# A change to a kernel

A Trainium2 kernel in Tile. Each change is traced through the code before it is run; then its result is given, and at the end why.

## The inputs

From the reference program:

~~~python
D_MODEL = 2048
BATCH = 1
SEQ = 512
DEPTH = 1
D_MIX = D_MODEL
D_CONV = D_MIX // 2
CONV_WIDTH = 3
N_HEADS = 8
HEAD_DIM = 128
D_ATTN = N_HEADS * HEAD_DIM
N_KV_HEADS = 2
GQA_GROUP = N_HEADS // N_KV_HEADS
D_KV = N_KV_HEADS * HEAD_DIM
N_BRANCH = 3
CMP_LEN = 32
CMP_STRIDE = 16
CMP_HIDDEN = 256
SLC_LEN = 64
N_SLC = 16
WINDOW = 512
Q_BLOCK = 128
ROPE_THETA = 10000.0
D_FF = 4 * D_MODEL
EPS = 1e-6
FORCE_BONUS = 1e4
D_IN = 3 * D_CONV + D_ATTN + 2 * N_BRANCH * D_KV + N_BRANCH * N_HEADS
kernel_name = "hybrid_shortconv_nsa_adaln_block"
_drawn_inputs = setup_inputs
def setup_inputs(seed: int = 0) -> dict:
    key = jax.random.key(seed)
    ks = jax.random.split(key, 24)
    f32 = jnp.float32
    def nrm(k, shape, s):
        return jax.random.normal(k, shape, f32) * s
    L = DEPTH
    return {
        "x": nrm(ks[0], (BATCH, SEQ, D_MODEL), 1.0),
        "c": nrm(ks[1], (BATCH, D_MODEL), 1.0),
        "w_ada": nrm(ks[2], (L, D_MODEL, 6 * D_MODEL), 0.5 * D_MODEL ** -0.5),
        "b_ada": nrm(ks[3], (L, 6 * D_MODEL), 0.02),
        "norm1_g": 1.0 + nrm(ks[4], (L, D_MODEL), 0.02),
        "w_in": nrm(ks[5], (L, D_MODEL, D_IN), D_MODEL ** -0.5),
        "conv_w": nrm(ks[6], (L, CONV_WIDTH, D_CONV), CONV_WIDTH ** -0.5),
        "conv_b": nrm(ks[7], (L, D_CONV), 0.02),
        "cmp_pe_k": nrm(ks[8], (L, CMP_LEN, HEAD_DIM), 0.1),
        "cmp_pe_v": nrm(ks[9], (L, CMP_LEN, HEAD_DIM), 0.1),
        "cmp_w1_k": nrm(ks[10], (L, CMP_LEN * HEAD_DIM, CMP_HIDDEN), (CMP_LEN * HEAD_DIM) ** -0.5),
        "cmp_w2_k": nrm(ks[11], (L, CMP_HIDDEN, HEAD_DIM), CMP_HIDDEN ** -0.5),
        "cmp_w1_v": nrm(ks[12], (L, CMP_LEN * HEAD_DIM, CMP_HIDDEN), (CMP_LEN * HEAD_DIM) ** -0.5),
        "cmp_w2_v": nrm(ks[13], (L, CMP_HIDDEN, HEAD_DIM), CMP_HIDDEN ** -0.5),
        "gnorm_conv_g": 1.0 + nrm(ks[14], (L, D_CONV), 0.02),
        "gnorm_attn_g": 1.0 + nrm(ks[15], (L, D_ATTN), 0.02),
        "w_out": nrm(ks[16], (L, D_MIX, D_MODEL), D_MIX ** -0.5),
        "norm2_g": 1.0 + nrm(ks[17], (L, D_MODEL), 0.02),
        "w_ff1": nrm(ks[18], (L, D_MODEL, D_FF), D_MODEL ** -0.5),
        "w_ff2": nrm(ks[19], (L, D_FF, D_MODEL), D_FF ** -0.5),
        "normf_g": 1.0 + nrm(ks[20], (D_MODEL,), 0.02),
    }
def setup_inputs(seed=0):
    import zlib
    import numpy as np
    out = dict(_drawn_inputs(seed))
    spreads = {}
    factors = {'norm1_g': 7.133,
     'conv_b': 191.53,
     'cmp_pe_k': 8.0,
     'cmp_pe_v': 13.234,
     'gnorm_conv_g': 112.316,
     'gnorm_attn_g': 109.901,
     'norm2_g': 18.091,
     'normf_g': 24.011}
    for name, (base, spread) in spreads.items():
        noise = np.random.default_rng([zlib.crc32(name.encode()), seed]).standard_normal(out[name].shape)
        drawn = base * np.exp(spread * noise) if base else spread * noise
        out[name] = __import__('jax').numpy.asarray(drawn.astype(out[name].dtype))
    for name, factor in factors.items():
        out[name] = (out[name] * factor).astype(out[name].dtype)
    return out
~~~

## The kernel

This version passes the check below. Parts that the changes do not touch are left out, as marked.

~~~python
import math
from contextlib import ExitStack
import concourse.bass as bass
import concourse.tile as tile
from concourse import mybir
from concourse._compat import with_exitstack
F32 = mybir.dt.float32
F32R = mybir.dt.float32r
BF16 = mybir.dt.bfloat16
AF = mybir.ActivationFunctionType
OP = mybir.AluOpType
AX = mybir.AxisListType
P = 128
T = 512
D = 2048
NK = D // P
HD = 128
NG = 2
NR = 4
NQ = T // P
NCMP = (T - 32) // 16 + 1
EPS = 1e-6
NEG = -1e30
SCALE = HD ** -0.5
BLOB = 1072
SLOT = 1032
NMAIN = 29
NSIDE = 7
PACE_B1 = [1, 1, 1, 2, 1, 1, 1, 2]
PACE_A2 = [1, 1, 1, 2, 1, 0, 0, 0]
PACE_B2 = [1, 1, 1, 1, 1, 1, 1, 1]
V_BADA, V_N1, V_CW, V_CB, V_GC, V_GA, V_N2, V_NF, V_END = 0, 96, 112, 136, 144, 152, 160, 176, 192
C_COS, C_SIN, C_ID, C_MASK, C_CMASK, C_ROW, C_END = 0, 512, 1024, 1152, 1280, 1408, 1409
M_SH1, M_SC1, M_G1, M_SH2, M_SC2, M_G2 = range(6)
@with_exitstack
def hybrid_layer(ctx: ExitStack, tc: tile.TileContext, a, out):
    nc = tc.nc
    PSUM = bass.MemoryType.PSUM
    consts = ctx.enter_context(tc.tile_pool(name="consts", bufs=1))
    small = ctx.enter_context(tc.tile_pool(name="small", bufs=4))
    mainp = ctx.enter_context(tc.tile_pool(name="mainp", bufs=NMAIN))
    dram = ctx.enter_context(tc.tile_pool(name="dram", bufs=1, space=bass.MemoryType.DRAM))
    front = ExitStack()
    attc = front.enter_context(tc.tile_pool(name="attc", bufs=1))
    stage = front.enter_context(tc.tile_pool(name="stage", bufs=2))
    def slot(dtype=F32, name="m"):
        return mainp.tile([P, SLOT], dtype, name=name, tag="m")
    def pair(dtype=F32, name="m"):
        return slot(dtype, name)[:, :2 * T].rearrange("p (a b) -> p a b", a=2)
    def temp(shape=(P, T), dtype=F32, name="t"):
        return small.tile(list(shape), dtype, name=name, tag="t", bufs=5)
    def accum(name="sacc"):
        return small.tile([P, T], F32, name=name, tag="acc2k", bufs=2)
    def load(src, cols=1024):
        raw = stage.tile([P, BLOB], F32, name="raw", bufs=3)
        nc.sync.dma_start(out=raw[:, :cols], in_=src)
        return raw
    def weights(src, cols=1024, spare=False):
        raw = load(src, cols)
        if spare:
            wh, wl = slot(F32R, name="swh"), slot(F32R, name="swl")
        else:
            wh = stage.tile([P, BLOB], F32R, name="wh")
            wl = stage.tile([P, BLOB], F32R, name="wl")
        nc.scalar.activation(wh[:, :cols], raw[:, :cols], AF.Copy)
        nc.vector.tensor_tensor(out=wl[:, :cols], in0=raw[:, :cols], in1=wh[:, :cols].bitcast(F32),
                                op=OP.subtract)
        return wh, wl
    def split(dst, src):
        nc.scalar.activation(dst[:, 0], src, AF.Copy)
        nc.vector.tensor_tensor(out=dst[:, 1], in0=src, in1=dst[:, 0].bitcast(F32), op=OP.subtract)
    def mm3(ps, lh, ll, rh, rl, start, stop, more=False):
        nc.tensor.matmul(ps, lh, rh, start=start, stop=False, skip_group_check=more)
        nc.tensor.matmul(ps, lh, rl, start=False, stop=False, skip_group_check=more)
        nc.tensor.matmul(ps, ll, rh, start=False, stop=stop, skip_group_check=more)
    cs = [pair(name="cs") for _ in range(2)]
    for i in range(2):
        src = a["c"][:, i * 1024:(i + 1) * 1024]
        nc.sync.dma_start(out=cs[i].rearrange("p a b -> p (a b)"),
                          in_=bass.AP(tensor=src.tensor, offset=src.offset, ap=[[0, P], [1, 1024]]))
    vec = consts.tile([P, V_END], F32, name="vec")
    nc.sync.dma_start(out=vec, in_=a["vec"][:, :V_END])
    xs = []
    for i in range(NK // 2):
        x2 = pair(name="x2")
        nc.sync.dma_start(out=x2, in_=a["xt"][i])
        xs.append(x2)
    ident = consts.tile([P, P], F32, name="ident")
    nc.sync.dma_start(out=ident, in_=a["cst"][:, C_ID:C_MASK])
    cst = attc.tile([P, C_END - C_MASK], F32, name="cst")
    nc.sync.dma_start(out=cst, in_=a["cst"][:, C_MASK:])
    cmask = cst[:, C_CMASK - C_MASK:C_ROW - C_MASK].rearrange("p (b n) -> p b n", b=NQ)
    rowv = cst[:, C_ROW - C_MASK:]
    ident_r = attc.tile([P, P], F32R, name="ident_r")
    mask_r = attc.tile([P, P], F32R, name="mask_r")
    rot = pair(name="rot")
    cos, sin = rot[:, 0], rot[:, 1]
    ones = consts.tile([P, P], F32, name="ones")
    nc.vector.memset(ones, 1.0)
    eps = consts.tile([P, 1], F32, name="eps")
    nc.vector.memset(eps, EPS)
    mod = consts.tile([P, 96], F32, name="mod")
    aff = consts.tile([P, 2 * NK], F32, name="aff")
    for i in range(2):
        th = pair(name="th")
        nc.scalar.activation(th, cs[i], AF.Tanh, scale=0.5)
        nc.vector.tensor_scalar(th, th, 1.0, 0.5, op0=OP.add, op1=OP.mult)
        nc.vector.tensor_tensor(out=cs[i], in0=cs[i], in1=th, op=OP.mult)
    nc.scalar.activation(small.tile([P, 1], F32, name="junk"), eps, AF.Sqrt)
    def ada(n, early=False):
        acc = small.tile([P, 2], F32, name="acc")
        for i in range(2):
            if early:
                w = slot(name="wa")[:, :1024]
                nc.sync.dma_start(out=w, in_=a["w_ada"][2 * n + i])
            else:
                w = load(a["w_ada"][2 * n + i])[:, :1024]
            scr = temp([P, 1024], BF16, name="scr")
            nc.vector.scalar_tensor_tensor(out=scr, in0=w, scalar=1.0,
                                           in1=cs[i].rearrange("p a b -> p (a b)"),
                                           op0=OP.mult, op1=OP.mult, accum_out=acc[:, i:i + 1])
        nc.vector.scalar_tensor_tensor(out=mod[:, n:n + 1], in0=acc[:, 0:1], scalar=acc[:, 1:2],
                                       in1=vec[:, V_BADA + n:V_BADA + n + 1], op0=OP.add, op1=OP.add)
    def col(which, k):
        return mod[:, which * NK + k:which * NK + k + 1]
    def row_norm(bank, square, width, dst, t0=0, t1=NQ):
        total = bank()
        for t in range(t0, t1):
            nc.tensor.matmul(total[:, t:t + 1], square[:, t * P:(t + 1) * P], ones[:, 0:1],
                             start=True, stop=True)
        row_bcast(bank, total[:, t0:t1], width, dst[:, t0 * P:t1 * P])
    def row_bcast(bank, total, width, dst):
        n = total.shape[-1]
        rs = small.tile([P, NQ], F32, name="rs")[:, :n]
        nc.scalar.activation(rs, total, AF.Sqrt, scale=1.0 / width, bias=eps)
        nc.vector.reciprocal(rs, rs)
        dg = temp([P, NQ, P], name="dg")[:, :n]
        nc.vector.tensor_tensor(out=dg, in0=ident[:, None, :].to_broadcast([P, n, P]),
                                in1=rs[:, :, None].to_broadcast([P, n, P]), op=OP.mult)
        ps = bank()
        nc.tensor.matmul(ps[:, :n * P], ones, dg.rearrange("p a b -> p (a b)"), start=True, stop=True)
        nc.scalar.activation(dst, ps[:, :n * P], AF.Copy)
    def modulated(dst, x, k, which, sh):
        t = temp(name="tmod")[:, :x.shape[-1]]
        nc.scalar.activation(t, x, AF.Identity, scale=aff[:, which * NK + k:which * NK + k + 1],
                             bias=col(sh, k))
        split(dst, t)
    def scale_col(which, k, sc, g):
        nc.vector.scalar_tensor_tensor(out=aff[:, which * NK + k:which * NK + k + 1], in0=col(sc, k),
                                       scalar=1.0, in1=vec[:, g + k:g + k + 1], op0=OP.add, op1=OP.mult)
    proj = ExitStack()
    side = proj.enter_context(tc.tile_pool(name="side", bufs=NSIDE, reuse_waits="tile"))
    psp = proj.enter_context(tc.tile_pool(name="psp", bufs=8, space=PSUM))
    def bank():
        return psp.tile([P, T], F32, name="ps")
    for i in range(NK // 2):
        sq = pair(name="sq2")
        nc.scalar.activation(sq, xs[i], AF.Square)
        if i == 0:
            sx = sq
        else:
            nc.vector.tensor_tensor(out=sx, in0=sx, in1=sq, op=OP.add)
    nc.vector.tensor_tensor(out=sx[:, 0], in0=sx[:, 0], in1=sx[:, 1], op=OP.add)
    rb = accum("rb")
    row_norm(bank, sx[:, 0], D, rb)
    def outer(ps, k, src, first, last, per=8, cut=0):
        wh, wl = weights(src)
        for n in range(per):
            s = slice((cut * per + n) * P, (cut * per + n + 1) * P)
            mm3(ps[n], wh[:, s], wl[:, s], hs[k][:, 0], hs[k][:, 1], first, last)
    hs = []
    part = {}
    todo = [w * NK + k for k in range(8, NK) for w in (M_SC1, M_SH1)]
    todo += [M_G1 * NK + k for k in range(NK)] + [w * NK + k for k in range(NK) for w in (M_SC2, M_SH2)] \
        + [M_G2 * NK + k for k in range(NK)]
    def more_ada(n, early=True):
        for _ in range(min(n, len(todo))):
            ada(todo.pop(0), early)
    for half in range(2):
        for grp in range(2):
            ps = [bank() for _ in range(8)]
            for k in range(8 * half, 8 * half + 8):
                if grp == 0:
                    x = xs[k // 2][:, k % 2]
                    nc.vector.tensor_tensor(out=x, in0=x, in1=rb, op=OP.mult)
                    if half == 0:
                        ada(M_SC1 * NK + k, True)
                        ada(M_SH1 * NK + k, True)
                    else:
                        more_ada(PACE_A2[k - 8], True)
                    scale_col(0, k, M_SC1, V_N1)
                    h = side.tile([P, 2, T], F32R, name="h") if k < NSIDE else pair(F32R, name="h_m")
                    modulated(h, x, k, 0, M_SH1)
                    hs.append(h)
                else:
                    more_ada((PACE_B1 if half == 0 else PACE_B2)[k % 8], True)
                outer(ps, k, a["w_kv"][k] if grp == 0 else a["w_cv"][k], k % 8 == 0, k % 8 == 7)
            for n in range(8):
                if half == 0:
                    if n % 2 == 0:
                        pp = pair(name="part")
                    part[grp, n] = pp[:, n % 2]
                    nc.scalar.activation(part[grp, n], ps[n], AF.Copy)
                else:
                    nc.vector.tensor_tensor(out=part[grp, n], in0=ps[n], in1=part[grp, n], op=OP.add)
        if half == 0:
            nc.scalar.activation(ident_r, ident, AF.Copy)
            nc.scalar.activation(mask_r, cst[:, :C_CMASK - C_MASK], AF.Copy)
            nc.sync.dma_start(out=rot, in_=a["cst"][:, C_COS:C_ID].rearrange("p (a b) -> p a b", a=2))
    def rope(dst, ps):
        t = pair(name="rt")
        nc.vector.tensor_tensor(out=t[:, 0], in0=ps, in1=cos, op=OP.mult)
        nc.vector.tensor_tensor(out=t[0:64, 1], in0=ps[64:128], in1=sin[64:128], op=OP.mult)
        nc.vector.tensor_tensor(out=t[64:128, 1], in0=ps[0:64], in1=sin[0:64], op=OP.mult)
        nc.vector.tensor_tensor(out=dst, in0=t[:, 0], in1=t[:, 1], op=OP.add)
    def rope_split(dst, ps, scale):
        t = temp(name="rs2")
        rope(t, ps)
        nc.scalar.activation(dst[:, 0], t, AF.Copy, scale=scale)
        nc.vector.scalar_tensor_tensor(out=dst[:, 1], in0=t, scalar=scale, in1=dst[:, 0].bitcast(F32),
                                       op0=OP.mult, op1=OP.subtract)
    kc = pair(name="kc")
    vc = [part[0, 2], part[0, 3]]
    for g in range(NG):
        rope(kc[:, g], part[0, g])
    kwin = [pair(F32R, name="kwin") for _ in range(NG)]
    kslc = [attc.tile([P, 2, 32 + T], F32R, name=f"kslc{g}") for g in range(NG)]
    for g in range(NG):
        rope_split(kslc[g][:, :, 32:], part[0, 4 + g], 1.0)
        rope_split(kwin[g], part[0, 6 + g], 1.0)
    background = []
    def tick():
        if background:
            try:
                next(background[0])
            except StopIteration:
                background.pop(0)
    def project(src, tiles):
        ps = bank()
        for half in range(2):
            wh, wl = weights(src(half))
            for j in range(8):
                k = half * 8 + j
                s = slice(j * P, (j + 1) * P)
                mm3(ps, wh[:, s], wl[:, s], tiles[k][:, 0], tiles[k][:, 1], k == 0, k == NK - 1)
            tick()
            more_ada(1)
        return ps
    vcmp = attc.tile([P, NG, 2, P], F32R, name="vcmp")
    cw2 = pair(name="cw2").rearrange("p a b -> p (a b)")[:, :576]
    nc.sync.dma_start(out=cw2, in_=a["vec"][:, V_END:])
    def compress(which, src):
        pe = cw2[:, which * 32:which * 32 + 32]
        w2 = [cw2[:, 64 + (which * 2 + i) * P:64 + (which * 2 + i + 1) * P] for i in range(2)]
# ... lines 255 to 288 left out
        nc.scalar.activation(tt, tt, AF.Tanh, scale=math.sqrt(2.0 / math.pi))
# ... lines 290 to 334 left out
        nc.scalar.activation(z, v, AF.Identity, scale=cw[2], bias=vec[:, V_CB + j:V_CB + j + 1])
# ... lines 336 to 350 left out
    gates = attc.tile([P, NQ, NG, NR, 3], F32, name="gates")
# ... lines 352 to 376 left out
    def head(n):
        q = pair(F32R, name="q")
        rope_split(q, raws[n], SCALE)
        qs.append(q)
    def mixed(j):
        y = ys[j // 2][:, j % 2]
        nc.vector.scalar_tensor_tensor(out=y, in0=y, scalar=vec[:, V_GC + j:V_GC + j + 1], in1=rc,
                                       op0=OP.mult, op1=OP.mult)
        m = pair(F32R, name="mix")
        split(m, y)
        mix.append(m)
    def between():
        for n in range(NR):
            head(n)
            yield
        for j in range(8):
            mixed(j)
            if j % 2:
                yield
# ... lines 396 to 419 left out
    pa = att.enter_context(tc.tile_pool(name="pa", bufs=8, reuse_waits="tile"))
    psw = att.enter_context(tc.tile_pool(name="psw", bufs=2, space=PSUM, reuse_waits="tile"))
    pss = att.enter_context(tc.tile_pool(name="pss", bufs=3, space=PSUM, reuse_waits="tile"))
    pst = att.enter_context(tc.tile_pool(name="pst", bufs=2, space=PSUM, reuse_waits="tile"))
    psv = att.enter_context(tc.tile_pool(name="psv", bufs=1, space=PSUM, reuse_waits="tile"))
    ssq = attc.tile([P, NG, NQ], F32, name="ssq")
    x1 = []
    def out_conv(m):
        if m % 2 == 0:
            x1.append(pair(name="x1"))
            out_conv.x = load(a["xt"][m // 2].rearrange("p a b -> p (a b)"))
        ps = psw.tile([P, T], F32, name="pw")
        wh, wl = weights(a["w_oc"][m])
        for k in range(8):
            s = slice(k * P, (k + 1) * P)
            mm3(ps, wh[:, s], wl[:, s], mix[k][:, 0], mix[k][:, 1], k == 0, k == 7)
        nc.vector.scalar_tensor_tensor(out=x1[m // 2][:, m % 2], in0=ps, scalar=col(M_G1, m),
                                       in1=out_conv.x[:, (m % 2) * T:(m % 2 + 1) * T],
                                       op0=OP.mult, op1=OP.add)
    def attention(g, qb):
        L = (qb + 1) * P
        qc = slice(qb * P, (qb + 1) * P)
        probs = {}
        pcx = attc.tile([P, NR + 3, 32], F32, name="pc", bufs=2)
# ... lines 444 to 446 left out
        for b in (1, 2):
# ... lines 448 to 451 left out
            nm = small.tile([P, NR], F32, name="nm")
            sm = small.tile([P, NR], F32, name="sm")
            cf = small.tile([P, NR], F32, name="cf")
            for r in range(NR):
                q = qs[g * NR + r]
                s = pss.tile([P, T], F32, name="s")
# ... lines 458 to 463 left out
                p = pa.tile([P, T], F32, name="p")
# ... lines 465 to 474 left out
        if L == T:
            s = pss.tile([P, T], F32, name="s")
# ... lines 477 to 482 left out
        nm = small.tile([P, NR], F32, name="nm")
        sm = small.tile([P, NR], F32, name="sm")
        cf = small.tile([P, NR], F32, name="cf")
# ... lines 486 to 496 left out
        pv = psv.tile([P, T], F32, name="pv")
        for b in (1, 2):
            for kb in range(qb + 1):
                pt = pst.tile([P, T], F32, name="pt")
                for r in range(NR):
                    nc.tensor.transpose(pt[:, r * P:(r + 1) * P], probs[b, r][:, kb * P:(kb + 1) * P], ident)
                tt = pa.tile([P, 2, T], F32R, name="tt", bufs=3)
# ... lines 504 to 506 left out
            if b == 1:
                pt = pst.tile([P, T], F32, name="pt")
# ... lines 509 to 511 left out
                tt = pa.tile([P, 2, T], F32R, name="tt", bufs=3)
                split(tt, pt)
                mm3(pv, vcmp[:, g, 0], vcmp[:, g, 1], tt[:, 0], tt[:, 1], False, False)
        sq = temp(name="sq")
# ... lines 516 to 518 left out
        sr = attc.tile([P, P], F32, name="sr")
        nc.vector.tensor_reduce(out=sr, in_=sq.rearrange("p (r t) -> p t r", r=NR), axis=AX.X, op=OP.add)
        st = pst.tile([P, T], F32, name="pt")
# ... lines 522 to 539 left out
    tot = small.tile([P, NQ], F32, name="tot")
    nc.vector.tensor_tensor(out=tot, in0=ssq[:, 0], in1=ssq[:, 1], op=OP.add)
    ra = accum("rc")
    row_bcast(lambda: pst.tile([P, T], F32, name="pt"), tot, 1024, ra)
# ... lines 544 to 557 left out
    ffp = ffn.enter_context(tc.tile_pool(name="ffp", bufs=2, reuse_waits="tile"))
    psf = ffn.enter_context(tc.tile_pool(name="psf", bufs=8, space=PSUM, reuse_waits="tile"))
    HT = T // 2
    LO, HI = slice(0, HT), slice(HT, T)
    halves = (LO, HI)
    whole = slice(0, T)
    def bankf():
        return psf.tile([P, T], F32, name="pf")
    def raw_blob(src):
        raw = ffp.tile([P, 1024], F32, name="rw", bufs=6)
        nc.sync.dma_start(out=raw, in_=src)
        return raw
    def hl_tile():
        t = ffp.tile([P, 2, 1024], F32R, name="hl", bufs=3)
        return t[:, 0], t[:, 1]
    def hilo(dst, src):
        nc.scalar.activation(dst[0], src, AF.Copy)
        nc.vector.tensor_tensor(out=dst[1], in0=src, in1=dst[0].bitcast(F32), op=OP.subtract)
        return dst
    def square_into(sacc, xm, c, first):
        if first:
            nc.scalar.activation(sacc[:, c], xm, AF.Square)
        else:
            sq = temp(name="sq")[:, c]
            nc.scalar.activation(sq, xm, AF.Square)
            nc.vector.tensor_tensor(out=sacc[:, c], in0=sacc[:, c], in1=sq, op=OP.add)
    def residual(ps, m, c):
        xm = x1[m // 2][:, m % 2, c]
        nc.vector.scalar_tensor_tensor(out=xm, in0=ps[:, c], scalar=col(M_G1, m), in1=xm,
                                       op0=OP.mult, op1=OP.add)
        square_into(sacc, xm, c, m == 0)
    x1d = [dram.tile([P, 2, T], F32, name=f"x1d{i}") for i in range(NK // 2)]
# ... lines 590 to 592 left out
        wh, wl = hilo(hl_tile(), raw_blob(a["w_oa"][k]))
# ... lines 594 to 601 left out
    for i in range(8):
        if i < 3:
            dst = hl_tile()
        elif i == 3:
            dst = [ffp.tile([P, 1024], F32R, name="sg", bufs=2) for _ in range(2)]
        elif i == 4:
            dst = [ffp.tile([P, 2, 2, HT], F32R, name="gt", bufs=3).rearrange("p a b c -> p (a b c)")
# ... lines 609 to 613 left out
    def late_out(hf):
        c = halves[hf]
        for i in range(8):
            wh, wl = kept[i]
            for k in range(8):
                s = slice(k * P, (k + 1) * P)
                mm3(pm[i][:, c], wh[:, s], wl[:, s], mixa[k][:, 0, c], mixa[k][:, 1, c], k == 0, k == 7)
            residual(pm[i], 8 + i, c)
            if i % 2:
                j = 4 + i // 2
                nc.gpsimd.dma_start(out=x1d[j][:, :, c], in_=x1[j][:, :, c])
# ... lines 625 to 627 left out
    def tslot():
        return slot(F32R, name="tk")[:, :4 * HT].rearrange("p (k h t) -> p k h t", k=2, h=2)
    def tsplit(dst, src):
        nc.scalar.activation(dst[:, :, 0], src, AF.Copy)
        nc.vector.tensor_tensor(out=dst[:, :, 1], in0=src, in1=dst[:, :, 0].bitcast(F32), op=OP.subtract)
    def sub(dst, x, y, op=OP.subtract):
        nc.vector.tensor_tensor(out=dst, in0=x, in1=y, op=op)
    def normed(kp, hf):
        c = halves[hf]
        x = x1[kp]
        t = temp((P, 2, HT), name="xr")
        nc.vector.tensor_tensor(out=t, in0=x[:, :, c], in1=r2[:, None, c].to_broadcast([P, 2, HT]),
                                op=OP.mult)
        for u in range(2):
            k = 2 * kp + u
            nc.scalar.activation(x[:, u, c], t[:, u], AF.Identity, scale=aff[:, NK + k:NK + k + 1],
                                 bias=col(M_SH2, k))
    def low_tokens():
        row_norm(bankf, sacc, D, r2, 0, 2)
        for kp in range(8):
            normed(kp, 0)
            for u, i in ((0, B1), (1, B2)):
                if kp % 2 == 0:
                    tok[i][kp // 2] = tslot()
                split(tok[i][kp // 2][:, kp % 2], x1[kp][:, u, LO])
# ... lines 653 to 672 left out
    def operands(raw, only=None):
        a11, a21, a22, a12 = raw
        s1, s2 = [ffp.tile([P, 1024], F32, name="sg", bufs=2) for _ in range(2)]
# ... lines 676 to 692 left out
        yield hilo(hl_tile(), a22)
    def run(ps, w, toks, first, last, base=0, n=8):
        wh, wl = w
        for k in range(n):
            s = slice((base + k) * P, (base + k + 1) * P)
            t = toks[k // 2][:, k % 2]
            mm3(ps[:, :HT], wh[:, s], wl[:, s], t[:, 0], t[:, 1], first and k == 0, last and k == n - 1, True)
    CHAIN = {B1: ("a", True, False), U6: ("b", True, False), T5: ("c", True, False),
             B2: ("a", False, True), T7: ("b", False, False), B3: ("c", False, True),
             T4: ("b", False, True)}
    gd = [[[dram.tile([P, 2, 2, HT], F32R, name=f"g{f}_{i}_{j}") for j in range(2)] for i in range(7)]
          for f in range(8)]
    g12d = [dram.tile([P, 2, 2, HT], F32R, name=f"g7_{j}") for j in range(2)]
    pre = {}
    def snapshot(p):
        p1 = ffp.tile([P, HT], F32, name="p1", bufs=3)
        nc.scalar.activation(p1, pre[p][0][:, :HT], AF.Copy)
        pre[p].append(p1)
    def ahead(p, i):
        w = hilo(hl_tile(), raw_blob(a["w_f1"][p, 0 if i == B1 else 3]))
        if i == B1:
            pre[p] = [bankf()]
        run(pre[p][0], w, tok[i], i == B1, True)
        if i == B1:
            snapshot(p)
    def ff1(p):
        early = p in pre
        raw = [raw_blob(a["w_f1"][p, b]) for b in range(4)]
        ps = {}
# ... lines 722 to 757 left out
        for src, idx in ((x, (B1, B2)), (z, (T5, T7)), (v, (U6, T4))):
            g = ffp.tile([P, 2, 2, HT], F32R, name="gt", bufs=3)
# ... lines 760 to 762 left out
        for j, dst in enumerate((gd[p // 4][B3], g12d) if p >= 28 else (gd[p // 4][B3],)):
            g = ffp.tile([P, 2, HT], F32R, name="gb", bufs=1)
# ... lines 765 to 782 left out
    ngate = consts.tile([P, NK], F32, name="ngate")
# ... lines 784 to 787 left out
    base = []
    def update(m, c, src, neg=False):
        xm = x1[m // 2][:, m % 2, c]
        gate = ngate[:, m:m + 1] if neg else col(M_G2, m)
        nc.vector.scalar_tensor_tensor(out=xm, in0=src, scalar=gate, in1=xm, op0=OP.mult, op1=OP.add)
    def final(m, c):
        xm = x1[m // 2][:, m % 2, c]
        square_into(sacc, xm, c, m == (c == HI))
        nc.scalar.activation(xm, xm, AF.Copy, scale=vec[:, V_NF + m:V_NF + m + 1])
    def finish(hf):
        c = halves[hf]
        row_norm(bankf, sacc, D, rf, 2 * hf, 2 * hf + 2)
        for k in range(NK // 2):
            xk = x1[k][:, :, c]
            nc.vector.tensor_tensor(out=xk, in0=xk, in1=rf[:, None, c].to_broadcast([P, 2, HT]), op=OP.mult)
            nc.sync.dma_start(out=out[hf, k], in_=xk)
    def shared(mp):
        update(2 * mp, HI, base[mp])
        update(2 * mp + 1, HI, base[mp], True)
        update(2 * mp + 1, LO, base[mp], True)
    def residual_pairs():
        for k in range(len(x1), len(x1) + 2):
            x1.append(pair(name="x1"))
            nc.gpsimd.dma_start(out=x1[k], in_=x1d[k])
        if len(base) < len(x1):
            e = slot(name="base")
            base.extend(e[:, j * HT:(j + 1) * HT] for j in range(4))
    def plain(q):
# ... lines 816 to 820 left out
        for b in (0, 3, 1, 2):
            dst = hl_tile() if b != 2 else [ffp.tile([P, 1024], F32R, name="sg", bufs=2) for _ in range(2)]
# ... lines 823 to 833 left out
    for f in range(8):
# ... lines 835 to 840 left out
        last = f == 7
        for q in range(3 if last else 4):
# ... lines 843 to 846 left out
            for i, w in enumerate(operands(raw)):
                ch, first, end = CHAIN[i]
                for j in range(2):
# ... lines 850 to 855 left out
                    if i == B1:
                        if f == 0:
                            nc.scalar.activation(base[mp], b, AF.Copy)
                        else:
                            sub(base[mp], b, base[mp], OP.add)
                        if last:
                            shared(mp)
                    elif i == U6:
                        update(m, HI, b, True)
                    elif i == T5:
                        update(m + 1, HI, b, True)
                    elif i == B2:
                        update(m, LO, b)
                        if last:
                            final(m, LO)
                    elif i == T7:
                        update(m + 1, HI, b)
                        if last:
                            final(m + 1, HI)
                    elif i == B3:
                        update(m, HI, b)
                        if last:
                            final(m, HI)
                    else:
                        update(m + 1, LO, b)
                        if last:
                            final(m + 1, LO)
    plain(3)
    ffn.close()
def _shape_constants(np):
    half = HD // 2
    inv = np.float32(10000.0) ** (-np.arange(0, HD, 2, dtype=np.float32) / np.float32(HD))
    ang = np.arange(T, dtype=np.float32)[None, :] * inv[:, None].astype(np.float32)
    cos, sin = np.cos(ang).astype(np.float32), np.sin(ang).astype(np.float32)
    cst = np.zeros((P, C_END), np.float32)
    cst[:half, C_COS:C_COS + T] = cst[half:, C_COS:C_COS + T] = cos
    cst[:half, C_SIN:C_SIN + T] = sin
    cst[half:, C_SIN:C_SIN + T] = -sin
    cst[:, C_ID:C_ID + P] = np.eye(P)
    i = np.arange(P)
    cst[:, C_MASK:C_MASK + P] = np.where(i[None, :] <= i[:, None], 0.0, NEG)
    n = np.arange(32)
    for b in range(NQ):
        ok = (16 * n[None, :] + 31 <= b * P + i[:, None]) & (n[None, :] < NCMP)
        cst[:, C_CMASK + b * 32:C_CMASK + (b + 1) * 32] = np.where(ok, 0.0, NEG)
    cst[:, C_ROW] = i >= 31
    return cst
def _layouts(np, x, c, w_ada, b_ada, norm1_g, w_in, conv_w, conv_b, cmp_pe_k, cmp_pe_v, cmp_w1_k,
             cmp_w2_k, cmp_w1_v, cmp_w2_v, gnorm_conv_g, gnorm_attn_g, w_out, norm2_g, w_ff1, w_ff2,
             normf_g):
    def tiles(w):
        k, n = w.shape
        h = k // 1024
        return w.reshape(h, 8, P, n // P, P).transpose(3, 0, 2, 1, 4).reshape(h * n // P, P, 1024)
    def cols(v):
        return v.reshape(-1, P).T
    def quads(w):
        w = w.reshape(-1, 2, 2, P, 1024)
        return np.stack([w[:, 0, 0], w[:, 1, 0], w[:, 1, 1], w[:, 0, 1]], axis=1)
    w_in = w_in[0]
    d = {"cst": _shape_constants(np)}
    d["c"] = c
    d["xt"] = x[0].T.reshape(NK // 2, 2, P, T).transpose(0, 2, 1, 3)
    d["w_ada"] = w_ada[0].T.reshape(96, P, 2, 1024).transpose(0, 2, 1, 3).reshape(192, P, 1024)
    d["vec"] = np.concatenate(
        [cols(b_ada), cols(norm1_g), cols(conv_w), cols(conv_b), cols(gnorm_conv_g), cols(gnorm_attn_g),
         cols(norm2_g), cols(normf_g), cmp_pe_k[0].T, cmp_pe_v[0].T, cmp_w2_k[0][:P], cmp_w2_k[0][P:],
         cmp_w2_v[0][:P], cmp_w2_v[0][P:]], axis=1)
    d["w_kv"] = np.concatenate([w_in[:, 4096:4864], w_in[:, 5120:5376]], axis=1).reshape(NK, P, 1024)
    conv = w_in[:, :3072].reshape(D, 3, 8, P)[:, [1, 2, 0]].transpose(0, 2, 1, 3).reshape(D, 3072)
    d["w_cv"] = conv[:, :1024].reshape(NK, P, 1024)
    d["w_conv"] = tiles(conv[:, 1024:])
    d["w_q"] = w_in[:, 3072:4096].reshape(8, 2, P, 2, 512).transpose(3, 0, 2, 1, 4).reshape(16, P, 1024)
    wv = [np.concatenate([w_in[:, 4864 + P * g:4864 + P * g + P], w_in[:, 5376 + P * g:5376 + P * g + P],
                          w_in[:, 5632 + 12 * g:5632 + 12 * g + 12]], axis=1)
          .reshape(4, 4, P, 268).transpose(0, 2, 1, 3).reshape(4, P, BLOB) for g in range(NG)]
    d["w_v"] = np.concatenate(wv)
    d["cmp_w1"] = np.concatenate([w[0].reshape(8, 4, P, 256).transpose(0, 2, 1, 3).reshape(8, P, 1024)
                                  for w in (cmp_w1_k, cmp_w1_v)])
    d["w_oc"] = tiles(w_out[0][:1024])
    d["w_oa"] = w_out[0][1024:, :1024].reshape(8, P, 1024)
    d["w_oa2"] = tiles(w_out[0][1024:, 1024:])
    d["w_f1"] = quads(w_ff1[0].reshape(8, 2, P, 32, 2, P).transpose(3, 4, 1, 2, 0, 5))
    d["w_f2"] = quads(w_ff2[0].reshape(8, 4, 2, P, 4, 2, 2, P).transpose(0, 4, 6, 2, 3, 5, 1, 7))
    return d
OUT_SHAPE = (2, NK // 2, P, 2, T // 2)
def unpack(out):
    return out.transpose(0, 4, 1, 3, 2).reshape(1, T, D)
def kernel(**inputs):
    import numpy as np
    import concourse.bacc as bacc
    from concourse.bass_utils import run_bass_kernel_spmd
    lay = _layouts(np, **{k: np.asarray(v) for k, v in inputs.items()})
    arrays = {f"in_{k}": np.ascontiguousarray(v) for k, v in lay.items()}
    nc = bacc.Bacc("TRN2", target_bir_lowering=False, num_devices=1)
    args = {k[3:]: nc.dram_tensor(k, v.shape, mybir.dt.from_np(v.dtype), kind="ExternalInput").ap()
            for k, v in arrays.items()}
    out = nc.dram_tensor("out", OUT_SHAPE, F32, kind="ExternalOutput").ap()
# ... lines 954 to 958 left out
~~~

## The check

Each version is built for the chip and then run in the instruction-level simulator with its race detector on. The run must end, and the outputs must be finite and agree with the reference within bounds. A version can fail by a data race, a semaphore race, a deadlock, NaN or inf, wrong values, a read of memory that it has not written, or a refusal by the build. The simulator fills memory that was never written with NaN and refuses most reads of bytes that still belong to an earlier tile. Tile gives a tile its slot at its first write; tiles of one tag take their slots in the order in which the code first writes them, while other ready work may be reordered; a deadlock over slots is found when the kernel is built. The race detector takes semaphore waits and drains, with what follows from them, as order. Queue order serves between TensorE's matmuls and transposes, except in the row-tile case below; on another engine it does not order a compute instruction's write after an earlier compute instruction's read, whatever the distance. It also counts as data races, when nothing orders them, two engines on one PSUM bank and 32-partition quadrant, reads included; two matmuls from different row tiles of one tiling mode into one bank and quadrant; and two Pool instructions in which different Q7 cores both read or both write the same 16 partitions, the cores being counted from each operand's start partition. A wait on an engine's compute instruction covers its earlier compute instructions. Most reads of SBUF or PSUM bytes last written under another tensor's name are refused, padding included.

## Change 1, to the kernel above

~~~diff
--- before.py
+++ after.py
@@ -26,11 +26,10 @@
 SLOT = 1032
 NMAIN = 29
 NSIDE = 7
-PACE_B1 = [1, 1, 1, 2, 1, 1, 1, 2]
-PACE_A2 = [1, 1, 1, 2, 1, 0, 0, 0]
-PACE_B2 = [1, 1, 1, 1, 1, 1, 1, 1]
-V_BADA, V_N1, V_CW, V_CB, V_GC, V_GA, V_N2, V_NF, V_END = 0, 96, 112, 136, 144, 152, 160, 176, 192
-C_COS, C_SIN, C_ID, C_MASK, C_CMASK, C_ROW, C_END = 0, 512, 1024, 1152, 1280, 1408, 1409
+NWA = 8
+V_BADA, V_N1, V_CW, V_CB, V_GC, V_GA, V_N2, V_NF, V_C, V_ID, V_END = \
+    0, 96, 112, 136, 144, 152, 160, 176, 192, 208, 336
+C_COS, C_SIN, C_MASK, C_CMASK, C_ROW, C_END = 0, 512, 1024, 1152, 1280, 1281
 M_SH1, M_SC1, M_G1, M_SH2, M_SC2, M_G2 = range(6)
 @with_exitstack
 def hybrid_layer(ctx: ExitStack, tc: tile.TileContext, a, out):
@@ -51,9 +50,12 @@
         return small.tile(list(shape), dtype, name=name, tag="t", bufs=5)
     def accum(name="sacc"):
         return small.tile([P, T], F32, name=name, tag="acc2k", bufs=2)
+    pinned = [False]
+    def pin(ins):
+        return tc.keep_in_program_order(ins) if pinned[0] else ins
     def load(src, cols=1024):
         raw = stage.tile([P, BLOB], F32, name="raw", bufs=3)
-        nc.sync.dma_start(out=raw[:, :cols], in_=src)
+        pin(nc.sync.dma_start(out=raw[:, :cols], in_=src))
         return raw
     def weights(src, cols=1024, spare=False):
         raw = load(src, cols)
@@ -62,33 +64,27 @@
         else:
             wh = stage.tile([P, BLOB], F32R, name="wh")
             wl = stage.tile([P, BLOB], F32R, name="wl")
-        nc.scalar.activation(wh[:, :cols], raw[:, :cols], AF.Copy)
-        nc.vector.tensor_tensor(out=wl[:, :cols], in0=raw[:, :cols], in1=wh[:, :cols].bitcast(F32),
-                                op=OP.subtract)
+        pin(nc.scalar.activation(wh[:, :cols], raw[:, :cols], AF.Copy))
+        pin(nc.vector.tensor_tensor(out=wl[:, :cols], in0=raw[:, :cols], in1=wh[:, :cols].bitcast(F32),
+                                    op=OP.subtract))
         return wh, wl
     def split(dst, src):
-        nc.scalar.activation(dst[:, 0], src, AF.Copy)
-        nc.vector.tensor_tensor(out=dst[:, 1], in0=src, in1=dst[:, 0].bitcast(F32), op=OP.subtract)
+        pin(nc.scalar.activation(dst[:, 0], src, AF.Copy))
+        pin(nc.vector.tensor_tensor(out=dst[:, 1], in0=src, in1=dst[:, 0].bitcast(F32), op=OP.subtract))
     def mm3(ps, lh, ll, rh, rl, start, stop, more=False):
-        nc.tensor.matmul(ps, lh, rh, start=start, stop=False, skip_group_check=more)
-        nc.tensor.matmul(ps, lh, rl, start=False, stop=False, skip_group_check=more)
-        nc.tensor.matmul(ps, ll, rh, start=False, stop=stop, skip_group_check=more)
-    cs = [pair(name="cs") for _ in range(2)]
-    for i in range(2):
-        src = a["c"][:, i * 1024:(i + 1) * 1024]
-        nc.sync.dma_start(out=cs[i].rearrange("p a b -> p (a b)"),
-                          in_=bass.AP(tensor=src.tensor, offset=src.offset, ap=[[0, P], [1, 1024]]))
+        pin(nc.tensor.matmul(ps, lh, rh, start=start, stop=False, skip_group_check=more))
+        pin(nc.tensor.matmul(ps, lh, rl, start=False, stop=False, skip_group_check=more))
+        pin(nc.tensor.matmul(ps, ll, rh, start=False, stop=stop, skip_group_check=more))
+    pinned[0] = True
     vec = consts.tile([P, V_END], F32, name="vec")
-    nc.sync.dma_start(out=vec, in_=a["vec"][:, :V_END])
+    pin(nc.sync.dma_start(out=vec, in_=a["vec"][:, :V_END]))
+    ident = vec[:, V_ID:V_END]
     xs = []
     for i in range(NK // 2):
         x2 = pair(name="x2")
-        nc.sync.dma_start(out=x2, in_=a["xt"][i])
+        pin(nc.sync.dma_start(out=x2, in_=a["xt"][i]))
         xs.append(x2)
-    ident = consts.tile([P, P], F32, name="ident")
-    nc.sync.dma_start(out=ident, in_=a["cst"][:, C_ID:C_MASK])
     cst = attc.tile([P, C_END - C_MASK], F32, name="cst")
-    nc.sync.dma_start(out=cst, in_=a["cst"][:, C_MASK:])
     cmask = cst[:, C_CMASK - C_MASK:C_ROW - C_MASK].rearrange("p (b n) -> p b n", b=NQ)
     rowv = cst[:, C_ROW - C_MASK:]
     ident_r = attc.tile([P, P], F32R, name="ident_r")
@@ -96,17 +92,27 @@
     rot = pair(name="rot")
     cos, sin = rot[:, 0], rot[:, 1]
     ones = consts.tile([P, P], F32, name="ones")
-    nc.vector.memset(ones, 1.0)
+    pin(nc.vector.memset(ones, 1.0))
     eps = consts.tile([P, 1], F32, name="eps")
-    nc.vector.memset(eps, EPS)
+    pin(nc.vector.memset(eps, EPS))
     mod = consts.tile([P, 96], F32, name="mod")
     aff = consts.tile([P, 2 * NK], F32, name="aff")
-    for i in range(2):
-        th = pair(name="th")
-        nc.scalar.activation(th, cs[i], AF.Tanh, scale=0.5)
-        nc.vector.tensor_scalar(th, th, 1.0, 0.5, op0=OP.add, op1=OP.mult)
-        nc.vector.tensor_tensor(out=cs[i], in0=cs[i], in1=th, op=OP.mult)
-    nc.scalar.activation(small.tile([P, 1], F32, name="junk"), eps, AF.Sqrt)
+    cs = [pair(name="cs") for _ in range(2)]
+    sc = small.tile([P, NK], F32, name="sc")
+    pin(nc.scalar.activation(sc, vec[:, V_C:V_ID], AF.Tanh, scale=0.5))
+    pin(nc.vector.tensor_scalar(sc, sc, 1.0, 0.5, op0=OP.add, op1=OP.mult))
+    pin(nc.vector.tensor_tensor(out=sc, in0=sc, in1=vec[:, V_C:V_ID], op=OP.mult))
+    pin(nc.scalar.activation(small.tile([P, 1], F32, name="junk"), eps, AF.Sqrt))
+    ring = [slot(name="wa")[:, :1024] for _ in range(NWA)]
+    turn = [0]
+    def dot(w, i, acc):
+        scr = temp([P, 1024], BF16, name="scr")
+        pin(nc.vector.scalar_tensor_tensor(out=scr, in0=w, scalar=1.0,
+                                           in1=cs[i].rearrange("p a b -> p (a b)"),
+                                           op0=OP.mult, op1=OP.mult, accum_out=acc[:, i:i + 1]))
+    def bias_in(n, acc):
+        pin(nc.vector.scalar_tensor_tensor(out=mod[:, n:n + 1], in0=acc[:, 0:1], scalar=acc[:, 1:2],
+                                           in1=vec[:, V_BADA + n:V_BADA + n + 1], op0=OP.add, op1=OP.add))
     def ada(n, early=False):
         acc = small.tile([P, 2], F32, name="acc")
         for i in range(2):
@@ -115,12 +121,18 @@
                 nc.sync.dma_start(out=w, in_=a["w_ada"][2 * n + i])
             else:
                 w = load(a["w_ada"][2 * n + i])[:, :1024]
-            scr = temp([P, 1024], BF16, name="scr")
-            nc.vector.scalar_tensor_tensor(out=scr, in0=w, scalar=1.0,
-                                           in1=cs[i].rearrange("p a b -> p (a b)"),
-                                           op0=OP.mult, op1=OP.mult, accum_out=acc[:, i:i + 1])
-        nc.vector.scalar_tensor_tensor(out=mod[:, n:n + 1], in0=acc[:, 0:1], scalar=acc[:, 1:2],
-                                       in1=vec[:, V_BADA + n:V_BADA + n + 1], op0=OP.add, op1=OP.add)
+            dot(w, i, acc)
+        bias_in(n, acc)
+    def ada_steps(n):
+        acc = small.tile([P, 2], F32, name="acc")
+        for i in range(2):
+            w = ring[turn[0] % NWA]
+            turn[0] += 1
+            pin(nc.sync.dma_start(out=w, in_=a["w_ada"][2 * n + i]))
+            dot(w, i, acc)
+            if i:
+                bias_in(n, acc)
+            yield 1.25
     def col(which, k):
         return mod[:, which * NK + k:which * NK + k + 1]
     def row_norm(bank, square, width, dst, t0=0, t1=NQ):
@@ -132,81 +144,163 @@
     def row_bcast(bank, total, width, dst):
         n = total.shape[-1]
         rs = small.tile([P, NQ], F32, name="rs")[:, :n]
-        nc.scalar.activation(rs, total, AF.Sqrt, scale=1.0 / width, bias=eps)
-        nc.vector.reciprocal(rs, rs)
+        pin(nc.scalar.activation(rs, total, AF.Sqrt, scale=1.0 / width, bias=eps))
+        pin(nc.vector.reciprocal(rs, rs))
+        ps = spread(bank, rs)
+        if dst is not None:
+            nc.scalar.activation(dst, ps[:, :n * P], AF.Copy)
+        return ps
+    def spread(bank, v):
+        n = v.shape[-1]
         dg = temp([P, NQ, P], name="dg")[:, :n]
-        nc.vector.tensor_tensor(out=dg, in0=ident[:, None, :].to_broadcast([P, n, P]),
-                                in1=rs[:, :, None].to_broadcast([P, n, P]), op=OP.mult)
+        pin(nc.vector.tensor_tensor(out=dg, in0=ident[:, None, :].to_broadcast([P, n, P]),
+                                    in1=v[:, :, None].to_broadcast([P, n, P]), op=OP.mult))
         ps = bank()
-        nc.tensor.matmul(ps[:, :n * P], ones, dg.rearrange("p a b -> p (a b)"), start=True, stop=True)
-        nc.scalar.activation(dst, ps[:, :n * P], AF.Copy)
-    def modulated(dst, x, k, which, sh):
+        pin(nc.tensor.matmul(ps[:, :n * P], ones, dg.rearrange("p a b -> p (a b)"), start=True, stop=True))
+        return ps
+    def modulate(x, k, which, sh):
         t = temp(name="tmod")[:, :x.shape[-1]]
-        nc.scalar.activation(t, x, AF.Identity, scale=aff[:, which * NK + k:which * NK + k + 1],
-                             bias=col(sh, k))
-        split(dst, t)
+        pin(nc.scalar.activation(t, x, AF.Identity, scale=aff[:, which * NK + k:which * NK + k + 1],
+                                 bias=col(sh, k)))
+        return t
     def scale_col(which, k, sc, g):
-        nc.vector.scalar_tensor_tensor(out=aff[:, which * NK + k:which * NK + k + 1], in0=col(sc, k),
-                                       scalar=1.0, in1=vec[:, g + k:g + k + 1], op0=OP.add, op1=OP.mult)
+        pin(nc.vector.scalar_tensor_tensor(out=aff[:, which * NK + k:which * NK + k + 1], in0=col(sc, k),
+                                           scalar=1.0, in1=vec[:, g + k:g + k + 1], op0=OP.add, op1=OP.mult))
     proj = ExitStack()
     side = proj.enter_context(tc.tile_pool(name="side", bufs=NSIDE, reuse_waits="tile"))
     psp = proj.enter_context(tc.tile_pool(name="psp", bufs=8, space=PSUM))
     def bank():
         return psp.tile([P, T], F32, name="ps")
+    spreads = [spread(bank, sc[:, 4 * i:4 * i + 4]) for i in range(4)]
+    total = bank()
+    sx = None
+    def sums(v, first):
+        for t in range(NQ):
+            pin(nc.tensor.matmul(total[:, t:t + 1], v[:, t * P:(t + 1) * P], ones[:, 0:1],
+                                 start=first, stop=not first, skip_group_check=True))
     for i in range(NK // 2):
         sq = pair(name="sq2")
-        nc.scalar.activation(sq, xs[i], AF.Square)
+        pin(nc.scalar.activation(sq, xs[i], AF.Square))
         if i == 0:
             sx = sq
+        elif i < 6:
+            pin(nc.vector.tensor_tensor(out=sx, in0=sx, in1=sq, op=OP.add))
+            if i == 5:
+                pin(nc.vector.tensor_tensor(out=sx[:, 0], in0=sx[:, 0], in1=sx[:, 1], op=OP.add))
+                sums(sx[:, 0], True)
+        elif i == 6:
+            s7 = sq
+            pin(nc.vector.tensor_tensor(out=s7[:, 0], in0=s7[:, 0], in1=s7[:, 1], op=OP.add))
         else:
-            nc.vector.tensor_tensor(out=sx, in0=sx, in1=sq, op=OP.add)
-    nc.vector.tensor_tensor(out=sx[:, 0], in0=sx[:, 0], in1=sx[:, 1], op=OP.add)
-    rb = accum("rb")
-    row_norm(bank, sx[:, 0], D, rb)
-    def outer(ps, k, src, first, last, per=8, cut=0):
-        wh, wl = weights(src)
-        for n in range(per):
-            s = slice((cut * per + n) * P, (cut * per + n + 1) * P)
-            mm3(ps[n], wh[:, s], wl[:, s], hs[k][:, 0], hs[k][:, 1], first, last)
+            for j in range(2):
+                pin(nc.vector.tensor_tensor(out=s7[:, 0], in0=s7[:, 0], in1=sq[:, j], op=OP.add))
+            sums(s7[:, 0], False)
+    for i in range(4):
+        pin(nc.scalar.activation(cs[i // 2][:, i % 2], spreads[i], AF.Copy))
     hs = []
     part = {}
-    todo = [w * NK + k for k in range(8, NK) for w in (M_SC1, M_SH1)]
-    todo += [M_G1 * NK + k for k in range(NK)] + [w * NK + k for k in range(NK) for w in (M_SC2, M_SH2)] \
+    todo = [M_G1 * NK + k for k in range(NK)] + [w * NK + k for k in range(NK) for w in (M_SC2, M_SH2)] \
         + [M_G2 * NK + k for k in range(NK)]
+    done = [0]
+    rb = accum("rb")
+    def tokens(k, r):
+        x = xs[k // 2][:, k % 2]
+        pin(nc.vector.tensor_tensor(out=x, in0=x, in1=r, op=OP.mult))
+        h = side.tile([P, 2, T], F32R, name="h") if k < NSIDE else pair(F32R, name="h_m")
+        t = modulate(x, k, 0, M_SH1)
+        pin(nc.scalar.activation(h[:, 0], t, AF.Copy))
+        return h, t
+    def low(h, t):
+        pin(nc.vector.tensor_tensor(out=h[:, 1], in0=t, in1=h[:, 0].bitcast(F32), op=OP.subtract))
+        hs.append(h)
+    def work():
+        late = None
+        for k in range(1, NK):
+            for w in (M_SC1, M_SH1):
+                for n, cost in enumerate(ada_steps(w * NK + k)):
+                    yield cost
+                    if late is not None and n == 0:
+                        low(*late)
+                        late = None
+                        yield 0.7
+                if w == M_SC1:
+                    scale_col(0, k, M_SC1, V_N1)
+            late = tokens(k, rb)
+            yield 0.9
+        low(*late)
+        yield 0.7
+        while todo:
+            yield from ada_steps(todo.pop(0))
+    steps = [("w_kv", k) for k in range(4)] + [("w_cv", k) for k in range(8)] \
+        + [("w_kv", k) for k in range(4, NK)] + [("w_cv", k) for k in range(8, NK)]
+    def blob(s):
+        return weights(a[steps[s][0]][steps[s][1]])
+    for c in ada_steps(M_SC1 * NK):
+        pass
+    scale_col(0, 0, M_SC1, V_N1)
+    rs = row_bcast(bank, total[:, :NQ], D, None)
+    for c in ada_steps(M_SH1 * NK):
+        pass
+    raw0 = load(a["w_kv"][0])
+    wh0 = stage.tile([P, BLOB], F32R, name="wh")
+    wl0 = stage.tile([P, BLOB], F32R, name="wl")
+    pin(nc.scalar.activation(wh0[:, :1024], raw0[:, :1024], AF.Copy))
+    ht = tokens(0, rs)
+    pin(nc.vector.tensor_tensor(out=wl0[:, :1024], in0=raw0[:, :1024], in1=wh0[:, :1024].bitcast(F32),
+                                op=OP.subtract))
+    low(*ht)
+    pin(nc.scalar.activation(rb, rs, AF.Copy))
+    flow = work()
+    clock, ready = 0.0, 0.0
+    w = (wh0, wl0)
+    banks = {}
+    for s, (name, k) in enumerate(steps):
+        grp = 0 if name == "w_kv" else 1
+        first = k == 0 or (k, grp) in ((4, 0), (8, 1))
+        last = k == NK - 1 or (k, grp) in ((3, 0), (7, 1))
+        if first:
+            ps = [bank() for _ in range(8)]
+        wh, wl = w
+        for n in range(8):
+            c = slice(n * P, (n + 1) * P)
+            mm3(ps[n], wh[:, c], wl[:, c], hs[k][:, 0], hs[k][:, 1], first, last)
+        ready = max(ready, clock) if s < 4 else ready
+        ready += 5.6
+        if s + 1 < len(steps):
+            nxt = steps[s + 1][1]
+            if s >= 4:
+                w = blob(s + 1)
+                clock += 1.2
+            while len(hs) <= nxt:
+                clock += next(flow)
+            if s < 4:
+                w = blob(s + 1)
+                clock += 1.2
+        if last:
+            for n in range(8):
+                if k < 8:
+                    if n % 2 == 0:
+                        pp = pair(name="part")
+                    part[grp, n] = pp[:, n % 2]
+                    pin(nc.scalar.activation(part[grp, n], ps[n], AF.Copy))
+                else:
+                    pin(nc.vector.tensor_tensor(out=part[grp, n], in0=ps[n], in1=part[grp, n], op=OP.add))
+                    clock += 0.7
+        while clock < ready - 1.0:
+            cost = next(flow, None)
+            if cost is None:
+                break
+            clock += cost
+        if s == 14:
+            pin(nc.sync.dma_start(out=cst, in_=a["cst"][:, C_MASK:]))
+            pin(nc.sync.dma_start(out=rot, in_=a["cst"][:, C_COS:C_MASK].rearrange("p (a b) -> p a b", a=2)))
+            pin(nc.scalar.activation(ident_r, ident, AF.Copy))
+        if s == 18:
+            pin(nc.scalar.activation(mask_r, cst[:, :C_CMASK - C_MASK], AF.Copy))
+    pinned[0] = False
     def more_ada(n, early=True):
         for _ in range(min(n, len(todo))):
             ada(todo.pop(0), early)
-    for half in range(2):
-        for grp in range(2):
-            ps = [bank() for _ in range(8)]
-            for k in range(8 * half, 8 * half + 8):
-                if grp == 0:
-                    x = xs[k // 2][:, k % 2]
-                    nc.vector.tensor_tensor(out=x, in0=x, in1=rb, op=OP.mult)
-                    if half == 0:
-                        ada(M_SC1 * NK + k, True)
-                        ada(M_SH1 * NK + k, True)
-                    else:
-                        more_ada(PACE_A2[k - 8], True)
-                    scale_col(0, k, M_SC1, V_N1)
-                    h = side.tile([P, 2, T], F32R, name="h") if k < NSIDE else pair(F32R, name="h_m")
-                    modulated(h, x, k, 0, M_SH1)
-                    hs.append(h)
-                else:
-                    more_ada((PACE_B1 if half == 0 else PACE_B2)[k % 8], True)
-                outer(ps, k, a["w_kv"][k] if grp == 0 else a["w_cv"][k], k % 8 == 0, k % 8 == 7)
-            for n in range(8):
-                if half == 0:
-                    if n % 2 == 0:
-                        pp = pair(name="part")
-                    part[grp, n] = pp[:, n % 2]
-                    nc.scalar.activation(part[grp, n], ps[n], AF.Copy)
-                else:
-                    nc.vector.tensor_tensor(out=part[grp, n], in0=ps[n], in1=part[grp, n], op=OP.add)
-        if half == 0:
-            nc.scalar.activation(ident_r, ident, AF.Copy)
-            nc.scalar.activation(mask_r, cst[:, :C_CMASK - C_MASK], AF.Copy)
-            nc.sync.dma_start(out=rot, in_=a["cst"][:, C_COS:C_ID].rearrange("p (a b) -> p a b", a=2))
     def rope(dst, ps):
         t = pair(name="rt")
         nc.vector.tensor_tensor(out=t[:, 0], in0=ps, in1=cos, op=OP.mult)
@@ -891,7 +985,6 @@
     cst[:half, C_COS:C_COS + T] = cst[half:, C_COS:C_COS + T] = cos
     cst[:half, C_SIN:C_SIN + T] = sin
     cst[half:, C_SIN:C_SIN + T] = -sin
-    cst[:, C_ID:C_ID + P] = np.eye(P)
     i = np.arange(P)
     cst[:, C_MASK:C_MASK + P] = np.where(i[None, :] <= i[:, None], 0.0, NEG)
     n = np.arange(32)
@@ -914,12 +1007,11 @@
         return np.stack([w[:, 0, 0], w[:, 1, 0], w[:, 1, 1], w[:, 0, 1]], axis=1)
     w_in = w_in[0]
     d = {"cst": _shape_constants(np)}
-    d["c"] = c
     d["xt"] = x[0].T.reshape(NK // 2, 2, P, T).transpose(0, 2, 1, 3)
     d["w_ada"] = w_ada[0].T.reshape(96, P, 2, 1024).transpose(0, 2, 1, 3).reshape(192, P, 1024)
     d["vec"] = np.concatenate(
         [cols(b_ada), cols(norm1_g), cols(conv_w), cols(conv_b), cols(gnorm_conv_g), cols(gnorm_attn_g),
-         cols(norm2_g), cols(normf_g), cmp_pe_k[0].T, cmp_pe_v[0].T, cmp_w2_k[0][:P], cmp_w2_k[0][P:],
+         cols(norm2_g), cols(normf_g), c[0].reshape(NK, P).T, np.eye(P, dtype=np.float32), cmp_pe_k[0].T, cmp_pe_v[0].T, cmp_w2_k[0][:P], cmp_w2_k[0][P:],
          cmp_w2_v[0][:P], cmp_w2_v[0][P:]], axis=1)
     d["w_kv"] = np.concatenate([w_in[:, 4096:4864], w_in[:, 5120:5376]], axis=1).reshape(NK, P, 1024)
     conv = w_in[:, :3072].reshape(D, 3, 8, P)[:, [1, 2, 0]].transpose(0, 2, 1, 3).reshape(D, 3072)
~~~

### Trace

1. Hunks in order.
 - Constants: the PACE lists go, `NWA = 8` comes; `vec` grows to 336 columns (c at 192, identity at 208); `cst` shrinks to 1281.
 - `pin` wraps `load`, `weights`, `split` and `mm3`.
 - Start: `ident` is now a view of `vec`; `cs` comes from `sc` through PSUM; `ring` holds 8 slots of tag "m".
 - `ada` is divided into `dot`/`bias_in`, with a new generator `ada_steps`.
 - `row_bcast` is divided, with a new `spread`; `modulated` becomes `modulate`.
 - Projection: `spreads` (4 banks), `total` (1 bank), `sums`, `tokens`, `low`, `work`, `steps`, and a clock that paces `flow`.
 - Host: `cst` loses the identity; c and the identity go into `vec`.

2. Do the layouts agree? `vec` is 192 + 16 + 128 = 336 columns, then 64 + 512 = 576 for `cw2`, which starts at `V_END`. `cst` is 512 + 512 + 128 + 128 + 1 = 1281, and its tile still has 257 columns. Growth is 576 B for `vec`, minus 512 B for the old `ident`, plus four small `sc` slots: too little to sum. These offsets match.

3. Does `cs` hold silu(c) in the right order? `sc[p, k]` is built from c[k*128+p]. `spread` makes dg[p, a, j] = ident[p, j] * v[p, a], and the product with `ones` leaves v[j, a] on every partition, flat index a*128 + j. Columns 4i..4i+3 fill bank i, copied to `cs[i // 2][:, i % 2]`. Order is right, and all 1024 columns of each `cs` are written before `dot`.

4. PSUM slots. `spreads` take 4 banks, `total` a fifth, the bank of `rs` a sixth. The `cs` copies free four, `row_bcast` frees `total`, and `pin(nc.scalar.activation(rb, rs, AF.Copy))` frees the last. All of that stands before the first group's eight banks are written. Each later group follows its predecessor's evacuation in the code. No cycle arises.

5. Tag "m", 29 slots. At the start: 8 `xs`, at most 8 squares, 2 `cs`, 8 ring = 26. Late: 2 `cs`, 8 ring, 8 `part`, 9 `h_m`, 1 `rot` = 28. In between, with tokens done through K, live `xs` plus `h_m` is at most 9 once `part` is full (K=12: 2+6; K=14: 1+8). It fits. `stage` holds two wh/wl pairs, and blob s+1 is written after the matmuls of s are emitted, so its two slots suffice.

6. `sums`: do two passes accumulate in one bank? Pass one, at i=5, issues four matmuls with `start=first` true, into columns 0, 1, 2, 3 of `total`. The Trainium skill's PSUM page says such a matmul clears the written-bits of the whole 2 KiB bank over the quadrants it writes, leaving data. After t=3 only column 3 has its bit set. Pass two, at i=7, has start false: columns 0, 1, 2 find clear bits and overwrite, column 3 adds. So for tokens 0..383 `total` holds only the squares of `xs[6]` and `xs[7]`, 4 of 16 chunks. The reciprocal root comes out near twice too large. That is a finite wrong value on every schedule; `skip_group_check=True` does not alter bits. (Old `row_norm` never added onto these columns, so it was safe.)

7. Who completes a column whose generator is left halfway? `ada_steps` yields after i=0, and only i=1 calls `bias_in`, the writer of `mod[:, n:n + 1]`. `work` has already popped n from `todo`. The loop can stop `flow` between the halves, so the count at its end is needed.

8. Flow costs: k=1 gives 4*1.25 + 0.9 = 5.9; k=2..15 give 6.6 each, the extra 0.7 being `low`; the last `low` gives 0.7; then 1.25 per half column.
 - s=0: ready 5.6; h1 needs 5.9 + 1.25 + 0.7, clock 7.85, blob 9.05.
 - s=1: ready 14.65, clock 16.85.
 - s=2: ready 22.45, clock 24.65.
 - s=3: ready 30.25; blob 25.85, then three 1.25 steps to 29.6.
 - From here ready = 30.25 + 5.6*(s-3).
 - s=9: ready 63.85, limit 62.85, clock 63.2, eight h tiles in `hs`; step 11 needs h7, which is present.

9. Later trips.
 - s=19: limit 118.85, clock 118.9.
 - s=20: blob 120.1, then 121.35, 122.6, 123.5, `low` 124.2, first `todo` half 125.45 (count 1).
 - s=21: limit 130.05, clock 130.4 (4).
 - s=22: 136.6 (8).
 - s=23: blob 137.8, eight adds of 0.7 give 143.4, over 141.25, so none.
 - s=24: 147.1 (10). s=25: 153.3 (14). s=26: 158.25 (17). s=27: 164.45 (21). s=28: 169.4 (24). s=29: 175.6 (28).
 - s=30: blob 176.8, limit 180.45, clock 180.55 (31).
 - s=31: no blob, eight adds give 186.15; ready 187.05, limit 186.05, no step.

 Cross-check: 31*1.2 + 16*0.7 + 5.9 + 14*6.6 + 0.7 + 31*1.25 = 37.2 + 11.2 + 99.0 + 38.75 = 186.15. The margin of 0.1 is well above rounding.

10. 31 half columns are 15 whole ones and the first half of the sixteenth. `todo` begins with `M_G1 * NK + k`, so the sixteenth is 2*16 + 15 = 47. Its `dot` for i=0 is emitted; its second DMA, second `dot` and `bias_in` are not. Does anything resume `flow`? After the loop only `pinned[0] = False` and `more_ada` follow, and `more_ada` takes the next entry, 48. No printed line writes `mod[:, 47]`. Readers: `out_conv` with `scalar=col(M_G1, m)` for m=15, whose call is left out, and `residual(pm[i], 8 + i, c)` at i=7, which is printed. The scalar pointer therefore reads bytes of `mod` never written. Were such a read let through, NaN in them would spread through `x1[7]`, `square_into` and the row norm to every output.

11. Remaining places. `tokens(0, rs)` has VectorE read one PSUM input beside an SBUF one, which is legal; the ACT copy of `rs` follows on the same bank, and Tile orders same-bank accesses of two engines. `rot` is loaded at s=14, before `rope`; `mask_r` at s=18 follows the `cst` load. Ring reuse waits on the earlier `dot`, a tracked write after read. Scales and biases of h_k are written by `scale_col` and `bias_in` before `tokens(k)`. These close.

12. Weighing. Two certain faults: the normaliser of tokens 0..383 loses its first pass (finite but wrong, visible only in the final comparison), and gate column 47 is never written, yet read in the out projection. The second is met during the run and overrides finite values by NaN, so it should be reported first. The forecast is a failure by a read of unwritten memory, with NaN as its visible sign; wrong values would remain behind it.

Verdict before the run: it reads memory that it has not written, or goes out of bounds (chance of passing: 2 in 100).

### Result

The version read memory that it had not written, or went out of bounds.

~~~text
RuntimeError: Attempt to read data for sbuf tensor mod_98 (id: 21) accessed memory that's uninitialized
~~~

## Trying a fix

Step 10 found it: `mod_98` is the `mod` tile, whose column 47 gets no `bias_in` because `flow` stops after 31 halves. An odd `turn[0]` needs one more step while pinned. Step 6's slip is mended too: only the first matmul may clear the bank's bits.

~~~diff
--- before.py
+++ after.py
@@ -178,5 +178,5 @@
         for t in range(NQ):
             pin(nc.tensor.matmul(total[:, t:t + 1], v[:, t * P:(t + 1) * P], ones[:, 0:1],
-                                 start=first, stop=not first, skip_group_check=True))
+                                 start=first and t == 0, stop=not first, skip_group_check=True))
     for i in range(NK // 2):
         sq = pair(name="sq2")
@@ -298,4 +298,6 @@
         if s == 18:
             pin(nc.scalar.activation(mask_r, cst[:, :C_CMASK - C_MASK], AF.Copy))
+    if turn[0] % 2:
+        next(flow)
     pinned[0] = False
     def more_ada(n, early=True):
~~~

`turn[0]` is 95 at the loop's end, so one step writes column 47 and leaves 48 entries for `more_ada`, against 56 before the change. In `total`, three columns now overwrite on clear bits in pass one and all four add in pass two. No tag or slot is added. What remains is a race or a wrong value in lines the stopped run had not reached, or a group rule about the missing start flags. Chance of passing: 85 in 100.

The patched version passed the check.

The run confirms the patched version as a whole; it was not run on a chip. The step for the open column cures the refused read and gives up nothing of the change beyond placing one half column inside the pinned part. The `start=first and t == 0` hunk follows the bank rule and keeps the two passes in one bank, but no run tested it alone. `sums` is the one printed place with that slip.

## Why change 1 failed

The rule that decides the case is in the code: a column popped from `todo` is written only if its generator runs on, and `while clock < ready - 1.0` ignores column boundaries. Before the change `ada` did both halves in one call, so no column could stay open. A chip would be harmed too: the gate of chunk 15 would be whatever bytes lay there (not run).

The second fault is read from the code and from the Trainium skill's PSUM page, and no run showed it alone. A start flag clears written-bits over the whole bank in the quadrants written, so where several sums in that bank and those quadrants are open together, each still to be added to later, only the first matmul among them may carry it. The old `row_norm` set it on every column safely, because nothing was added afterwards.

The trace in hindsight. The forecast of the failure class was right, and steps 7 to 10 decided it: the clock, the 31 halves and column 47 all recount, and the version with both hunks passes. Step 12 is false in "overrides finite values by NaN" and "with NaN as its visible sign": the simulator refused the read of `mod` itself, and no NaN was reported.

Step 10 is false in calling the next entry 48. After the `M_G1` columns `todo` continues with `w * NK + k` for w in `(M_SC2, M_SH2)`, so the next entry is 4*16 = 64 and 48 comes second; column 47 is skipped either way.

Step 6's fault was mended in the same try, so the pass does not show what it would have done alone. The message names `mod` but no column; that it is column 47 comes from the recount. Which read of column 47 came first rests on left-out lines, since the call of `out_conv` is not printed; the missing write does not depend on it.

To carry over. When work that was done in one call becomes a generator advanced by a pacing clock, run the clock to its last trip and check that every item already popped from the queue has had its final write, or that later code resumes the generator before the item is read.
